# A change to a kernel

A Trainium2 kernel in Tile for eight cores. Each change is traced through the code before it is run; then its result is given, and at the end why.

## The inputs

From the reference program:

~~~python
D_MODEL = 1024
BATCH = 1
SEQ = 512
DEPTH = 1
HEAD_DIM = 64
N_Q_HEADS = D_MODEL // HEAD_DIM
N_KV_HEADS = N_Q_HEADS // 4
D_CONV = D_MODEL
CONV_WIDTH = 3
WINDOW = 128
BLOCK = 128
D_FF = ((8 * D_MODEL // 3 + 127) // 128) * 128
EPS = 1e-6
SPLITS = [D_CONV, D_CONV, D_CONV,
          N_Q_HEADS * HEAD_DIM, N_KV_HEADS * HEAD_DIM, N_KV_HEADS * HEAD_DIM,
          D_MODEL, D_MODEL]
D_IN = sum(SPLITS)
kernel_name = "hybrid_gated_conv_swa_encoder_block"
_drawn_inputs = setup_float32
def setup_float32(seed: int = 0) -> dict:
    key = jax.random.key(0)
    ks = jax.random.split(key, 16)
    nrm = jax.random.normal
    f32 = jnp.float32
    L, D = DEPTH, D_MODEL
    return {
        "x": nrm(ks[0], (BATCH, SEQ, D), f32),
        "c": nrm(ks[1], (BATCH, D), f32),
        "w_ada": nrm(ks[2], (L, D, 6 * D), f32) * (0.5 * D ** -0.5),
        "b_ada": nrm(ks[3], (L, 6 * D), f32) * 0.01,
        "norm1_gain": 1.0 + 0.02 * nrm(ks[4], (L, D), f32),
        "w_in": nrm(ks[5], (L, D, D_IN), f32) * D ** -0.5,
        "conv_w": nrm(ks[6], (L, CONV_WIDTH, D_CONV), f32) * CONV_WIDTH ** -0.5,
        "q_gain": 1.0 + 0.02 * nrm(ks[7], (L, HEAD_DIM), f32),
        "k_gain": 1.0 + 0.02 * nrm(ks[8], (L, HEAD_DIM), f32),
        "sink": 0.5 * nrm(ks[9], (L, N_Q_HEADS), f32),
        "w_o": nrm(ks[10], (L, D, D), f32) * D ** -0.5,
        "norm2_gain": 1.0 + 0.02 * nrm(ks[11], (L, D), f32),
        "w_up": nrm(ks[12], (L, D, 2 * D_FF), f32) * D ** -0.5,
        "ffn_conv_w": nrm(ks[13], (L, CONV_WIDTH, D_FF), f32) * CONV_WIDTH ** -0.5,
        "ffn_conv_b": 0.01 * nrm(ks[14], (L, D_FF), f32),
        "w_down": nrm(ks[15], (L, D_FF, D), f32) * D_FF ** -0.5,
    }
def setup_float32(seed=0):
    import zlib
    import numpy as np
    out = dict(_drawn_inputs(seed))
    spreads = {}
    factors = {'b_ada': 4.606,
     'norm1_gain': 7.692,
     'q_gain': 200.0,
     'k_gain': 200.0,
     'sink': 8.0,
     'norm2_gain': 64.0,
     'ffn_conv_b': 200.0}
    for name, (base, spread) in spreads.items():
        noise = np.random.default_rng([zlib.crc32(name.encode()), seed]).standard_normal(out[name].shape)
        drawn = base * np.exp(spread * noise) if base else spread * noise
        out[name] = __import__('jax').numpy.asarray(drawn.astype(out[name].dtype))
    for name, factor in factors.items():
        out[name] = (out[name] * factor).astype(out[name].dtype)
    return out
def setup_inputs():
    return {k: jnp.asarray(v).astype(jnp.bfloat16) for k, v in setup_float32(0).items()}
~~~

## The kernel

This version passes the check below.

~~~python
import numpy as np
import ml_dtypes
from concourse import mybir
import concourse.bass as bass
ALL = ("core_a", "core_b", "hbm")
def input_shard_spec():
    return {
        "conv_w": (None, None, ALL),
        "sink": (None, ALL),
        "ffn_conv_w": (None, None, ALL),
        "ffn_conv_b": (None, ALL),
    }
def kernel(tc, ins, outs):
    nc = tc.nc
    bf = mybir.dt.bfloat16
    f32 = mybir.dt.float32
    A = mybir.AluOpType
    F = mybir.ActivationFunctionType
    EPS = 1e-6
    G8 = [list(range(8))]
    x, w_ada, w_in = ins["x"][0], ins["w_ada"][0], ins["w_in"][0]
    w_o, w_up, w_down = ins["w_o"][0], ins["w_up"][0], ins["w_down"][0]
    out = outs[0][0]
    q = np.arange(128)[:, None]
    j = np.arange(384)[None, :]
    dist = np.abs(q + 128 - j)
    nd = np.where(dist <= 128, -dist.astype(np.float32), np.float32(-1e32))
    sel = np.zeros((128, 128), np.float32)
    sel[0:64, 0:64] = sel[0:64, 64:128] = np.eye(64)
    cst_d = nc.inline_tensor(np.concatenate([np.eye(128, dtype=np.float32), sel, nd], 1).astype(ml_dtypes.bfloat16), name="cst")
    slopes = (2.0 ** (-8.0 * np.arange(1, 17) / 16)).astype(np.float32).reshape(8, 2)
    half = np.repeat([[1.0, 0.0], [0.0, 1.0]], 4, axis=0).astype(np.float32)
    sl_d = nc.inline_tensor(np.concatenate([slopes, half], 1), name="slopes")
    def after(inst, dep):
        tc.add_manual_dep(inst.ins, dep.ins.name,
                          mybir.DependencyInfo(mybir.DependencyClass.Sync, mybir.DependencyReason.DATA),
                          reason="keep the DMA queues free for the exchange")
    with tc.sbuf_pool(name="sb", bufs=1) as P, tc.psum_pool(name="ps", bufs=1) as PS, \
            tc.sbuf_pool(name="wk", bufs=2) as W:
        def bank(tag, shape=(128, 512), dt=f32):
            return PS.tile(list(shape), dt, name=tag, tag=tag, bufs={"mm": 3, "sc": 2, "pT": 1, "oT": 1, "sm": 1}[tag])
        mod1 = P.tile([128, 8, 2], f32, name="mod1")
        mod2 = P.tile([128, 8, 4], f32, name="mod2")
        zr = P.tile([128, 8, 128], bf, name="zr")
        hp = [P.tile([128, 8, 128], bf, name=f"hp{i}") for i in range(4)]
        sqr = P.tile([128, 8, 128], bf, name="sqr")
        actr = [P.tile([128, 8, 128], bf, name=f"actr{i}") for i in range(3)]
        fing = [P.tile([128, 8, 256], bf, name=f"fing{i}") for i in range(2)]
        bufs = [mod1, mod2, zr, sqr] + hp + actr + fing
        with tc.collective(replica_groups=G8, sems=13, shared_outs=[b[:] for b in bufs]) as cc, \
                tc.manual_schedule():
            sem = iter(cc.sems)
            def send(dst, src, how, pattern):
                s = next(sem)
                inc = cc.remote_dma_broadcast_einops(dst[:], src, remote_sem=s, **{how: pattern})
                trig = cc.last_trigger
                cc.wait_inc(s, inc, acquire=[dst[:]])
                return trig
            ld = nc.sync.dma_start
            gd = nc.gpsimd.dma_start
            xt = [P.tile([128, 1024], bf, name=f"xt{t}", tag=f"xtam{t}") for t in range(4)]
            prA = P.tile([8, 128], bf, name="prA")
            prN = P.tile([16, 128], bf, name="prN")
            prQ = P.tile([8, 128], bf, name="prQ")
            prB = P.tile([32, 128], bf, name="prB")
            nc.vector.memset(prB[:], 0.0)
            cst = P.tile([128, 640], bf, name="cst_sb")
            ident, sel2, negd = cst[:, 0:128], cst[0:64, 128:256], cst[:, 256:640]
            wada1 = P.tile([128, 8, 256], bf, name="wada1")
            nc.scalar.preload_act_table_set("natural_log_exp_and_others")
            nc.scalar.dma_start(out=prA[0:8, :], in_=ins["c"][0].rearrange("(k p) -> k p", p=128))
            for t in range(2):
                ld(out=xt[t][:], in_=x[t * 128:(t + 1) * 128, :])
            nc.scalar.dma_start(out=cst[:, 0:256], in_=cst_d[:, 0:256])
            pid = nc.sync.partition_id()
            ld(out=prN[8:10, :], in_=ins["b_ada"][0, bass.ds(pid * 256, 256)].rearrange("(k p) -> k p", p=128))
            ld(out=wada1[:], in_=w_ada[:, bass.ds(pid * 256, 256)].rearrange("(k p) c -> p k c", p=128))
            nc.scalar.dma_start(out=prN[0:8, :], in_=ins["norm1_gain"][0].rearrange("(k p) -> k p", p=128))
            for t in range(2, 4):
                ld(out=xt[t][:], in_=x[t * 128:(t + 1) * 128, :])
            sinkb = P.tile([128, 2], bf, name="sinkb")
            slp = P.tile([128, 4], f32, name="slp")
            for i, nm in enumerate(("q_gain", "k_gain")):
                gd(out=prQ[i:i + 1, :].rearrange("p (h c) -> p h c", h=2), in_=ins[nm][0:1, :].unsqueeze(1).to_broadcast([1, 2, 64]))
            gd(out=prQ[2:5, :], in_=ins["conv_w"][0])
            gd(out=sinkb[:], in_=ins["sink"][0:1, :].to_broadcast([128, 2]))
            pidg = nc.gpsimd.partition_id()
            gd(out=prB[8:12, :], in_=ins["b_ada"][0, bass.ds(pidg * 512 + 2048, 512)].rearrange("(k p) -> k p", p=128))
            gd(out=prB[0:4, :], in_=ins["norm2_gain"][0, bass.ds((pidg // 4) * 512, 512)].rearrange("(k p) -> k p", p=128))
            gd(out=slp[:], in_=sl_d[bass.ds(pidg, 1), :].to_broadcast([128, 4]))
            for jj in range(3):
                n = 128 if jj < 2 else 96
                gd(out=prB[12 + 3 * jj:15 + 3 * jj, 0:n], in_=ins["ffn_conv_w"][0, :, 128 * jj:128 * jj + n])
            gd(out=prB[21:23, :], in_=ins["ffn_conv_b"][0, 0:256].rearrange("(k p) -> k p", p=128))
            gd(out=prB[23:24, 0:96], in_=ins["ffn_conv_b"][0:1, 256:352])
            SEC = {"q": 3072, "cc": 1024, "cu": 2048, "cb": 0, "ga": 4608, "gb": 5632}
            win = {}
            def load_win(nm):
                win[nm] = P.tile([128, 8, 128], bf, name="w_" + nm)
                return ld(out=win[nm][:], in_=w_in[:, bass.ds(pid * 128 + SEC[nm], 128)].rearrange("(k p) c -> p k c", p=128))
            load_win("q")
            ld(out=cst[:, 256:640], in_=cst_d[:, 256:640])
            eps = P.tile([128, 1], f32, name="eps")
            nc.vector.memset(eps[:], EPS)
            ones = P.tile([128, 512], bf, name="ones")
            nc.vector.memset(ones[:], 1.0)
            oblk = P.tile([128, 128], bf, name="oblk")
            nc.vector.memset(oblk[:], 0.0)
            nc.vector.memset(oblk[0:64, 0:64], 1.0)
            nc.vector.memset(oblk[64:128, 64:128], 1.0)
            wps = bank("sm")
            for _ in range(7):
                nc.tensor.matmul(wps[:], lhsT=ones[:, 0:128], rhs=ones[:], start=True, stop=True)
            xT = P.tile([128, 8, 512], bf, name="xT")
            ss = P.tile([128, 8], f32, name="ss")
            rs = P.tile([128, 4], f32, name="rs")
            def sq_act(t):
                sq = W.tile([128, 512], bf, name="sqa")
                nc.scalar.activation(sq[:], xt[t][:, 0:512], F.Square, accum_out=ss[:, 2 * t:2 * t + 1])
            def sq_dve(t):
                sq = W.tile([128, 512], bf, name="sqv")
                nc.vector.tensor_tensor_reduce(sq[:], xt[t][:, 512:1024], xt[t][:, 512:1024], 1.0, 0.0, A.mult, A.add, ss[:, 2 * t + 1:2 * t + 2])
            def rstd1(t):
                nc.vector.tensor_tensor(ss[:, 2 * t:2 * t + 1], ss[:, 2 * t:2 * t + 1], ss[:, 2 * t + 1:2 * t + 2], op=A.add)
                nc.scalar.activation(rs[:, t:t + 1], ss[:, 2 * t:2 * t + 1], F.Ln, scale=1.0 / 1024, bias=eps[:])
                nc.scalar.activation(rs[:, t:t + 1], rs[:, t:t + 1], F.Exp, scale=-0.5)
            def norm(t):
                xn = W.tile([128, 1024], bf, name="xn")
                nc.vector.tensor_scalar(xn[:], xt[t][:], rs[:, t:t + 1], None, op0=A.mult)
                tp = (bank("mm", (128, 4, 128), bf), bank(("pT", "oT")[t % 2], (128, 4, 128), bf))
                for k in range(8):
                    nc.tensor.transpose(tp[k // 4][:, k % 4, :], xn[:, k * 128:(k + 1) * 128], ident)
                return tp
            def evac(t, tp):
                nc.vector.tensor_copy(xT[:, 0:4, t * 128:(t + 1) * 128], tp[0][:])
                nc.scalar.copy(xT[:, 4:8, t * 128:(t + 1) * 128], tp[1][:])
            def warm(k):
                wps = bank("sm")
                for _ in range(k):
                    nc.tensor.matmul(wps[:], lhsT=ones[:, 0:128], rhs=ones[:], start=True, stop=True)
            def matvec(wt, n, bada, name, tag="sc"):
                ps = bank(tag)
                for jj in range(n):
                    for k in range(8):
                        nc.tensor.matmul(ps[:, jj:jj + 1], lhsT=wt[:, k, jj * 128:(jj + 1) * 128], rhs=cact[:, k:k + 1],
                                         start=(k == 0), stop=(k == 7))
                ms = P.tile([128, n], f32, name=name)
                return ms, nc.vector.tensor_tensor(ms[:], ps[:, 0:n], bada, op=A.add)
            prAT = P.tile([128, 18], f32, name="prAT")
            cact = P.tile([128, 8], bf, name="cact")
            pps = bank("sc", (128, 32), bf)
            nc.tensor.transpose(pps[:, 0:8], prA[:], cst[0:8, 0:8])
            pn = bank("sc", (128, 32), bf)
            nc.tensor.transpose(pn[:, 0:10], prN[0:10, :], cst[0:10, 0:10])
            sq_act(0)
            sq_dve(0)
            sq_act(1)
            rstd1(0)
            nc.vector.tensor_copy(prAT[:, 0:8], pps[:, 0:8])
            ce = P.tile([128, 8], f32, name="ce")
            nc.scalar.activation(ce[:], prAT[:, 0:8], F.Exp, scale=-1.0)
            sq_dve(1)
            nc.vector.tensor_copy(prAT[:, 8:18], pn[:, 0:10])
            nc.vector.tensor_scalar(ce[:], ce[:], 1.0, None, op0=A.add)
            nc.vector.reciprocal(ce[:], ce[:])
            nc.vector.tensor_tensor(cact[:], ce[:], prAT[:, 0:8], op=A.mult)
            rstd1(1)
            tp0 = norm(0)
            ms1, ms1_op = matvec(wada1, 2, prAT[:, 16:18], "ms1")
            t_mod1 = send(mod1, ms1[:], "repeat", "R p f -> S p R f")
            tp1 = norm(1)
            sq_dve(2)
            nc.scalar.copy(xT[:, 4:8, 0:128], tp0[1][:])
            sq_act(2)
            rstd1(2)
            nc.vector.tensor_copy(xT[:, 0:4, 0:128], tp0[0][:])
            sq_dve(3)
            sq_act(3)
            warm(3)
            tp2 = norm(2)
            rstd1(3)
            evac(1, tp1)
            warm(2)
            tp3 = norm(3)
            evac(2, tp2)
            warm(2)
            evac(3, tp3)
            kvo = (pid // 2) * 64
            wkv = P.tile([128, 8, 2, 64], bf, name="w_kv")
            for r in range(2):
                d = ld(out=wkv[:, :, r, :], in_=w_in[:, bass.ds(kvo + 4096 + 256 * r, 64)].rearrange("(k p) c -> p k c", p=128))
                after(d, ms1_op)
            for nm in ("gb", "cc", "cu", "ga", "cb"):
                load_win(nm)
            wada2 = P.tile([128, 8, 512], bf, name="wada2")
            ld(out=wada2[:], in_=w_ada[:, bass.ds(pid * 512 + 2048, 512)].rearrange("(k p) c -> p k c", p=128))
            half_c = (pid // 4) * 512
            xo = P.tile([128, 512], bf, name="xo")
            ld(out=xo[:], in_=x[bass.ds((pid % 4) * 128, 128), bass.ds(half_c, 512)])
            wo = P.tile([128, 8, 512], bf, name="wo")
            for i in range(2):
                ld(out=wo[:, 4 * i:4 * i + 4, :], in_=w_o[i * 512:(i + 1) * 512, bass.ds(half_c, 512)].rearrange("(k p) c -> p k c", p=128))
            wua = P.tile([128, 8, 352], bf, name="wua")
            wug = P.tile([128, 8, 352], bf, name="wug")
            for wt, o in ((wua, 0), (wug, 2816)):
                for i in range(2):
                    ld(out=wt[:, 4 * i:4 * i + 4, :], in_=w_up[i * 512:(i + 1) * 512, bass.ds(pid * 352 + o, 352)].rearrange("(k p) c -> p k c", p=128))
            wd = [P.tile([128, 8, 512], bf, name=f"wd{i}") for i in range(3)]
            wdv = w_down.rearrange("(r f) c -> f r c", r=8)
            chunks = []
            for jj in range(3):
                n = 128 if jj < 2 else 96
                for r in range(0, 8, 2):
                    d = ld(out=wd[jj][:n, r:r + 2, :], in_=wdv[jj * 128:jj * 128 + n, r:r + 2, bass.ds(half_c, 512)])
                    if len(chunks) > 2:
                        after(d, chunks[-3])
                    chunks.append(d)
            m1 = mod1[:].rearrange("p r j -> p (r j)")
            a1 = P.tile([128, 8], f32, name="a1")
            nc.vector.scalar_tensor_tensor(a1[:], m1[:, 8:16], 1.0, prAT[:, 8:16], op0=A.add, op1=A.mult)
            hT = xT
            for k in range(8):
                if k in (2, 5):
                    nc.scalar.activation(hT[:, k, :], xT[:, k, :], F.Identity, scale=a1[:, k:k + 1], bias=m1[:, k:k + 1])
                else:
                    nc.vector.tensor_scalar(hT[:, k, :], xT[:, k, :], a1[:, k:k + 1], m1[:, k:k + 1], op0=A.mult, op1=A.add)
            def proj_mm(ps, lhs, ks=range(8)):
                for k in ks:
                    nc.tensor.matmul(ps[:], lhsT=lhs(k), rhs=hT[:, k, :], start=(k == 0), stop=(k == 7))
            def wl(nm):
                return lambda k: win[nm][:, k, :]
            ppq = bank("pT", (128, 32), bf)
            nc.tensor.transpose(ppq[:, 0:5], prQ[0:5, :], cst[0:5, 0:5])
            prQT = P.tile([128, 5], f32, name="prQT")
            nc.vector.tensor_copy(prQT[:], ppq[:, 0:5])
            cwf = prQT[:, 2:5]
            qkg = P.tile([128, 1], f32, name="qkg")
            nc.vector.scalar_tensor_tensor(qkg[:], prQT[:, 0:1], 0.125, prQT[:, 1:2], op0=A.mult, op1=A.mult)
            nsink = P.tile([128, 2], f32, name="nsink")
            nc.vector.tensor_scalar(nsink[:], sinkb[:], -1.0, None, op0=A.mult)
            bias = P.tile([128, 2, 384], f32, name="bias")
            for h in range(2):
                nc.vector.tensor_scalar(bias[:, h, :], negd, slp[:, h:h + 1], None, op0=A.mult)
            sbs = {}
            for n in range(3):
                w = 384 if n else 256
                sbs[n] = P.tile([128, 2, 385], f32, name=f"sbs{n}")
                nc.gpsimd.tensor_copy(sbs[n][:, :, w], nsink[:])
            sbs[3] = sbs[0]
            qps = bank("mm")
            proj_mm(qps, wl("q"))
            sqq = W.tile([128, 512], bf, name="sqt")
            nc.scalar.activation(sqq[:], qps[:], F.Square)
            kps = bank("mm")
            kvl = lambda k: wkv[:, k, :, :]
            proj_mm(kps, kvl, range(0, 3))
            qss = bank("sc")
            nc.tensor.matmul(qss[:], lhsT=oblk[:], rhs=sqq[:], start=True, stop=True)
            proj_mm(kps, kvl, range(3, 8))
            def rstd(pss):
                r = W.tile([128, 512], f32, name="rqk")
                nc.scalar.activation(r[:], pss[:], F.Ln, scale=1.0 / 64, bias=eps[:])
                nc.scalar.activation(r[:], r[:], F.Exp, scale=-0.5)
                return r
            rq = rstd(qss)
            sqk = W.tile([128, 512], bf, name="sqt")
            nc.scalar.activation(sqk[0:64, :], kps[0:64, :], F.Square)
            kvs = P.tile([128, 512], bf, name="kvs")
            nc.vector.tensor_copy(kvs[:], kps[:])
            qn = P.tile([128, 512], bf, name="qn")
            nc.vector.scalar_tensor_tensor(qn[:], qps[:], qkg[:], rq[:], op0=A.mult, op1=A.mult)
            gbp = bank("mm")
            proj_mm(gbp, wl("gb"), range(0, 2))
            kss = bank("sc")
            nc.tensor.matmul(kss[:], lhsT=ones[0:64, 0:128], rhs=sqk[0:64, :], start=True, stop=True)
            proj_mm(gbp, wl("gb"), range(2, 4))
            kd = bank("sc")
            nc.tensor.matmul(kd[:], lhsT=sel2, rhs=kvs[0:64, :], start=True, stop=True)
            vps = bank("pT", (128, 4, 64), bf)
            for t in range(4):
                nc.tensor.transpose(vps[:, t, :], kvs[64:128, t * 128:(t + 1) * 128], cst[64:128, 64:128])
            proj_mm(gbp, wl("gb"), range(4, 8))
            rk = rstd(kss)
            nc.scalar.preload_act_table(F.Tanh)
            vt = P.tile([128, 4, 64], bf, name="vt")
            nc.vector.tensor_copy(vt[:], vps[:])
            kn = P.tile([128, 512], bf, name="kn")
            nc.vector.tensor_tensor(kn[:], kd[:], rk[:], op=A.mult)
            st = {}
            def scores(n):
                k0, k1 = max(0, n - 1), min(3, n + 1)
                nk = k1 - k0 + 1
                w = nk * 128
                off = (k0 - (n - 1)) * 128
                m = W.tile([128, 2], f32, name="m")
                den = W.tile([128, 2], f32, name="den")
                p = W.tile([128, 2, 386], bf, name="p")
                for h in range(2):
                    sc = bank("sc")
                    nc.tensor.matmul(sc[:, 0:w], lhsT=qn[64 * h:64 * h + 64, n * 128:(n + 1) * 128],
                                     rhs=kn[64 * h:64 * h + 64, k0 * 128:k0 * 128 + w], start=True, stop=True)
                    nc.vector.tensor_tensor_reduce(sbs[n][:, h, 0:w], sc[:, 0:w], bias[:, h, off:off + w], -1.0,
                                                   nsink[:, h:h + 1], A.add, A.min, m[:, h:h + 1])
                st[n] = (k0, nk, p, den, m)
            def exps(n):
                k0, nk, p, den, m = st[n]
                w = nk * 128
                for h in range(2):
                    nc.scalar.activation(p[:, h, 0:w + 1], sbs[n][:, h, 0:w + 1], F.Exp, scale=-1.0, bias=m[:, h:h + 1], accum_out=den[:, h:h + 1])
            def pscale(n):
                k0, nk, p, den, m = st[n]
                nc.vector.reciprocal(den[:], den[:])
                for h in range(2):
                    nc.vector.tensor_scalar(p[:, h, 0:nk * 128], p[:, h, 0:nk * 128], den[:, h:h + 1], None, op0=A.mult)
            def ptrans(n):
                k0, nk, p, den, m = st[n]
                pT = bank("pT", (128, 2, 3, 128), bf)
                pTs = W.tile([128, 2, 3, 128], bf, name="pTs")
                for h in range(2):
                    for kb in range(nk):
                        nc.tensor.transpose(pT[:, h, kb, :], p[:, h, kb * 128:(kb + 1) * 128], ident)
                st[n] = (k0, nk, pTs, pT)
            def pcopy(n):
                k0, nk, pTs, pT = st[n]
                nc.scalar.copy(pTs[:, :, 0:nk, :], pT[:, :, 0:nk, :])
            z = P.tile([128, 2, 512], bf, name="z")
            z1 = P.tile([128, 512], f32, name="z1")
            z2 = P.tile([128, 512], f32, name="z2")
            tb = P.tile([128, 512], f32, name="tb")
            def pv(n):
                k0, nk, pTs, _ = st[n]
                oT = bank("oT", (128, 128))
                for h in range(2):
                    for kb in range(nk):
                        nc.tensor.matmul(oT[64 * h:64 * h + 64, :], lhsT=vt[:, k0 + kb, :],
                                         rhs=pTs[:, h, kb, :], start=(kb == 0), stop=(kb == nk - 1))
                st[n] = oT
            def gate(n):
                sl = slice(n * 128, (n + 1) * 128)
                nc.vector.scalar_tensor_tensor(z2[:, sl], tb[:, sl], 1.0, st[n][:], op0=A.add, op1=A.mult)
            nc.scalar.activation(tb[:], gbp[:], F.Tanh, scale=0.5)
            ccp, cup, gap, cbp = bank("mm"), None, None, None
            proj_mm(ccp, wl("cc"), range(0, 2))
            ppb = bank("sm", (128, 32), bf)
            nc.tensor.transpose(ppb[:, 0:24], prB[0:24, :], cst[0:24, 0:24])
            scores(0)
            exps(0)
            prBT = P.tile([128, 24], f32, name="prBT")
            nc.vector.tensor_copy(prBT[:], ppb[:, 0:24])
            g2n = prBT[:, 0:4]
            fcw = lambda n, tap, jj: prBT[0:n, 12 + 3 * jj + tap:13 + 3 * jj + tap]
            fcb = lambda n, jj: prBT[0:n, 21 + jj:22 + jj]
            proj_mm(ccp, wl("cc"), range(2, 6))
            scores(1)
            exps(1)
            proj_mm(ccp, wl("cc"), range(6, 8))
            pscale(0)
            cup = bank("mm")
            proj_mm(cup, wl("cu"), range(0, 3))
            scores(2)
            ptrans(0)
            pcopy(0)
            exps(2)
            ccs = P.tile([128, 512], f32, name="ccs")
            nc.scalar.copy(ccs[:], ccp[:])
            proj_mm(cup, wl("cu"), range(3, 6))
            pscale(1)
            pv(0)
            scores(3)
            proj_mm(cup, wl("cu"), range(6, 8))
            ptrans(1)
            pcopy(1)
            exps(3)
            gate(0)
            pscale(2)
            ms2, _ = matvec(wada2, 4, prBT[:, 8:12], "ms2", "sm")
            t_m2 = send(mod2, ms2[:], "repeat", "R p f -> S p R f")
            xop = bank("sm", (128, 4, 128), bf)
            for k in range(4):
                nc.tensor.transpose(xop[:, k, :], xo[:, k * 128:(k + 1) * 128], ident)
            xoT = P.tile([128, 4, 128], f32, name="xoT", tag="w_q")
            nc.scalar.copy(xoT[:], xop[:])
            gap = bank("mm")
            proj_mm(gap, wl("ga"), range(0, 3))
            pv(1)
            ptrans(2)
            u = P.tile([128, 512], f32, name="u")
            nc.vector.tensor_tensor(u[:], cup[:], ccs[:], op=A.mult)
            cv = P.tile([128, 512], f32, name="cv")
            nc.scalar.activation(cv[:], u[:], F.Copy, scale=cwf[:, 1:2])
            pcopy(2)
            gate(1)
            pscale(3)
            proj_mm(gap, wl("ga"), range(3, 8))
            pv(2)
            ptrans(3)
            nc.vector.scalar_tensor_tensor(cv[:, 1:512], u[:, 0:511], cwf[:, 0:1], cv[:, 1:512], op0=A.mult, op1=A.add)
            nc.vector.scalar_tensor_tensor(cv[:, 0:511], u[:, 1:512], cwf[:, 2:3], cv[:, 0:511], op0=A.mult, op1=A.add)
            gate(2)
            ta = P.tile([128, 512], f32, name="ta")
            nc.scalar.activation(ta[:], gap[:], F.Tanh, scale=0.5)
            pcopy(3)
            wv_ = P.tile([128, 512], f32, name="wv_", tag="ccs")
            nc.vector.scalar_tensor_tensor(wv_[:], ta[:], 1.0, cv[:], op0=A.add, op1=A.mult)
            cbs = []
            for i in range(2):
                cbp = bank("mm", (128, 256))
                for k in range(8):
                    nc.tensor.matmul(cbp[:], lhsT=win["cb"][:, k, :], rhs=hT[:, k, i * 256:i * 256 + 256], start=(k == 0), stop=(k == 7))
                    if i == 0 and k == 3:
                        pv(3)
                        gate(3)
                cbs.append(cbp)
            warm(4)
            m2 = mod2[:].rearrange("p r j -> p (r j)")
            sh2 = P.tile([128, 8], bf, name="sh2")
            nc.vector.tensor_copy(sh2[:], m2[:, 8:16])
            m2h = m2.rearrange("p (s h b) -> p s h b", s=4, h=2)
            mo = P.tile([128, 4, 4], f32, name="mo")
            nc.vector.tensor_scalar(mo[:], m2h[:, :, 0, :], slp[:, 2:3], None, op0=A.mult)
            nc.vector.scalar_tensor_tensor(mo[:], m2h[:, :, 1, :], slp[:, 3:4], mo[:], op0=A.mult, op1=A.add)
            g1h = P.tile([128, 4], f32, name="g1h")
            nc.vector.tensor_scalar(g1h[:], mo[:, 0, :], 0.5, None, op0=A.mult)
            a2 = P.tile([128, 4], f32, name="a2")
            nc.vector.scalar_tensor_tensor(a2[:], mo[:, 2, :], 1.0, g2n, op0=A.add, op1=A.mult)
            g1a = P.tile([128, 4], f32, name="g1a")
            nc.vector.tensor_tensor(g1a[:], g1h[:], a2[:], op=A.mult)
            xoa = P.tile([128, 4, 128], f32, name="xoa", tag="w_kv")
            nc.gpsimd.tensor_tensor(xoa[:], xoT[:], a2[:].unsqueeze(2).to_broadcast([128, 4, 128]), op=A.mult)
            for i in range(2):
                sl = slice(i * 256, i * 256 + 256)
                nc.vector.tensor_tensor(z1[:, sl], cbs[i][:], wv_[:, sl], op=A.mult)
                nc.vector.tensor_tensor(z[:, 0, sl], z1[:, sl], z2[:, sl], op=A.add)
                nc.scalar.copy(z[:, 1, sl], z[:, 0, sl])
            t_z = send(zr, z[:].rearrange("p d (g t) -> p (d g) t", g=4), "rearrange", "R p S t -> S p R t")
            nc.scalar.preload_act_table_set("natural_log_exp_and_others")
            NB = [128, 128, 96]
            shp = bank("sm")
            for gi, wt in ((0, wua), (1, wug)):
                for jj in range(3):
                    n = NB[jj]
                    for k in range(8):
                        nc.tensor.matmul(shp[0:n, gi * 3 + jj:gi * 3 + jj + 1], lhsT=wt[:, k, jj * 128:jj * 128 + n], rhs=sh2[:, k:k + 1],
                                         start=(k == 0), stop=(k == 7))
            x1 = P.tile([128, 4, 128], f32, name="x1", tag="w_gb")
            sq1 = P.tile([128, 4, 128], f32, name="sq1")
            sqb = P.tile([128, 128], bf, name="sqb")
            yps = []
            for b in range(4):
                yp = bank(("mm", "mm", "mm", "pT")[b], (128, 128))
                for r in range(8):
                    nc.tensor.matmul(yp[:], lhsT=wo[:, r, b * 128:(b + 1) * 128], rhs=zr[:, r, :], start=(r == 0), stop=(r == 7))
                hs = P.tile([128, 128], bf, name=f"hs{b}")
                nc.vector.scalar_tensor_tensor(hs[:], yp[:], g1a[:, b:b + 1], xoa[:, b, :], op0=A.mult, op1=A.add)
                send(hp[b], hs[:], "repeat", "R p t -> S p R t")
                nc.vector.scalar_tensor_tensor(x1[:, b, :], yp[:], g1h[:, b:b + 1], xoT[:, b, :], op0=A.mult, op1=A.add)
                nc.scalar.activation(sq1[:, b, :], x1[:, b, :], F.Square)
            nc.vector.tensor_tensor(sq1[:, 0, :], sq1[:, 0, :], sq1[:, 1, :], op=A.add)
            nc.vector.tensor_tensor(sq1[:, 0, :], sq1[:, 0, :], sq1[:, 2, :], op=A.add)
            nc.vector.tensor_tensor(sqb[:], sq1[:, 0, :], sq1[:, 3, :], op=A.add)
            send(sqr, sqb[:], "repeat", "R p t -> S p R t")
            shb = P.tile([128, 6], f32, name="shb")
            for c0, c1, n in ((0, 2, 128), (2, 3, 96), (3, 5, 128), (5, 6, 96)):
                nc.vector.tensor_copy(shb[0:n, c0:c1], shp[0:n, c0:c1])
            bt = P.tile([128, 3], f32, name="bt")
            am = [P.tile([128, 514], f32, name=f"am{jj}", tag=f"xtam{jj}") for jj in range(3)]
            for jj in range(3):
                n = NB[jj]
                nc.vector.tensor_tensor(bt[0:n, jj:jj + 1], fcw(n, 0, jj), fcw(n, 1, jj), op=A.add)
                nc.vector.tensor_tensor(bt[0:n, jj:jj + 1], bt[0:n, jj:jj + 1], fcw(n, 2, jj), op=A.add)
                nc.vector.tensor_tensor(bt[0:n, jj:jj + 1], bt[0:n, jj:jj + 1], shb[0:n, jj:jj + 1], op=A.mult)
                nc.vector.tensor_tensor(bt[0:n, jj:jj + 1], bt[0:n, jj:jj + 1], fcb(n, jj), op=A.add)
                nc.vector.tensor_scalar(am[jj][0:n, 0:1], shb[0:n, jj:jj + 1], -1.0, None, op0=A.mult)
                nc.vector.tensor_scalar(am[jj][0:n, 513:514], shb[0:n, jj:jj + 1], -1.0, None, op0=A.mult)
            NB = [128, 128, 96]
            KS = (0, 4, 1, 5, 2, 6, 3, 7)
            def up_mm(ps, wt, jj, ks):
                n = NB[jj]
                for k in ks:
                    nc.tensor.matmul(ps[0:n, :], lhsT=wt[:, k, jj * 128:jj * 128 + n], rhs=hp[k % 4][:, 4 * (k // 4):4 * (k // 4) + 4, :],
                                     start=(k == KS[0]), stop=(k == KS[-1]))
            r2f = P.tile([128, 512], f32, name="r2f")
            gl, at = {}, {}
            def a_mul(ps, jj):
                n = NB[jj]
                nc.vector.tensor_tensor(am[jj][0:n, 1:513], ps[0:n, :], r2f[0:n, :], op=A.mult)
            ats, t2s = {}, {}
            def a_tap(jj, dve=False):
                n = NB[jj]
                ats[jj] = P.tile([128, 512], f32, name=f"at{jj}", tag=("z1", "z2", "ta")[jj])
                t2s[jj] = P.tile([128, 512], f32, name=f"t2{jj}", tag=("w_cc", "w_cu", "w_ga")[jj])
                nc.scalar.activation(ats[jj][0:n, :], am[jj][0:n, 1:513], F.Identity, scale=fcw(n, 1, jj), bias=bt[0:n, jj:jj + 1])
                if dve:
                    nc.vector.scalar_tensor_tensor(ats[jj][0:n, :], am[jj][0:n, 2:514], fcw(n, 2, jj), ats[jj][0:n, :], op0=A.mult, op1=A.add)
                    return
                nc.scalar.activation(t2s[jj][0:n, :], am[jj][0:n, 2:514], F.Copy, scale=fcw(n, 2, jj))
                nc.gpsimd.tensor_tensor(ats[jj][0:n, :], ats[jj][0:n, :], t2s[jj][0:n, :], op=A.add)
            def a_gelu(jj):
                n = NB[jj]
                nc.vector.scalar_tensor_tensor(ats[jj][0:n, :], am[jj][0:n, 0:512], fcw(n, 0, jj), ats[jj][0:n, :], op0=A.mult, op1=A.add)
                gl[jj] = P.tile([128, 512], f32, name=f"gl{jj}", tag=("u", "cv", "tb")[jj])
                nc.scalar.activation(gl[jj][0:n, :], ats[jj][0:n, :], F.Gelu_apprx_tanh)
            act = [P.tile([128, 2, 512], bf, name=f"act{i}") for i in range(3)]
            nc.gpsimd.memset(act[2][96:128, :, :], 0.0)
            def g_post(ps, jj):
                n = NB[jj]
                gm = W.tile([128, 512], f32, name="gm", tag="rqk")
                nc.vector.tensor_tensor(gm[0:n, :], ps[0:n, :], r2f[0:n, :], op=A.mult)
                for i in range(2):
                    sl = slice(i * 256, i * 256 + 256)
                    nc.vector.scalar_tensor_tensor(act[jj][0:n, 0, sl], gm[0:n, sl], shb[0:n, 3 + jj:4 + jj], gl[jj][0:n, sl], op0=A.add, op1=A.mult)
                    nc.scalar.copy(act[jj][0:n, 1, sl], act[jj][0:n, 0, sl])
                return send(actr[jj], act[jj][:].rearrange("p d (g t) -> p (d g) t", g=4), "rearrange", "R p S t -> S p R t")
            ap = [bank("mm") for _ in range(3)]
            for i in range(4):
                for jj in range(3):
                    up_mm(ap[jj], wua, jj, KS[2 * i:2 * i + 2])
            g0, g1 = bank("sc"), bank("sc")
            up_mm(g0, wug, 0, KS[0:2])
            ssp = bank("oT")
            for i in range(2):
                nc.tensor.matmul(ssp[:], lhsT=ones[:, 0:128], rhs=sqr[:, 4 * i:4 * i + 4, :], start=(i == 0), stop=(i == 1))
            nc.scalar.activation(r2f[:], ssp[:], F.Ln, scale=1.0 / 1024, bias=eps[:])
            nc.scalar.activation(r2f[:], r2f[:], F.Exp, scale=-0.5)
            nc.scalar.preload_act_table(F.Gelu_apprx_tanh)
            up_mm(g0, wug, 0, KS[2:8])
            up_mm(g1, wug, 1, KS)
            a_mul(ap[0], 0)
            a_mul(ap[1], 1)
            a_mul(ap[2], 2)
            a_tap(0, True)
            a_tap(1)
            a_gelu(0)
            g_post(g0, 0)
            a_tap(2)
            a_gelu(1)
            g_post(g1, 1)
            a_gelu(2)
            g2p = bank("mm")
            up_mm(g2p, wug, 2, KS)
            g_post(g2p, 2)
            def down(tag, jj, ps=None, bs=range(4)):
                ps = bank(tag, (128, 4, 128)) if ps is None else ps
                n = NB[jj]
                for b in bs:
                    for r in range(8):
                        nc.tensor.matmul(ps[:, b, :], lhsT=wd[jj][0:n, r, b * 128:(b + 1) * 128], rhs=actr[jj][0:n, r, :],
                                         start=(r == 0), stop=(r == 7))
                return ps
            def down_add(ps, dst, bs=range(4)):
                for b in bs:
                    nc.vector.scalar_tensor_tensor(dst[:, b, :], ps[:, b, :], mo[:, 3, b:b + 1], x1[:, b, :], op0=A.mult, op1=A.add)
            x2 = P.tile([128, 4, 128], bf, name="x2")
            def finish(ps, i):
                down_add(ps, x2, (2 * i, 2 * i + 1))
                fp = bank("pT", (128, 2, 128), bf)
                for b in range(2):
                    nc.tensor.transpose(fp[:, b, :], x2[:, 2 * i + b, :], ident)
                fin = P.tile([128, 256], bf, name=f"fin{i}")
                nc.vector.tensor_copy(fin[:], fp[:].rearrange("p i c -> p (i c)"))
                send(fing[i], fin[:], "repeat", "R p f -> S p R f")
                for d in range(2):
                    c0 = d * 512 + i * 256
                    ld(out=out[:, c0:c0 + 256].rearrange("(g t) c -> t g c", g=4), in_=fing[i][:, 4 * d:4 * d + 4, :])
            for jj in range(2):
                down_add(down("mm", jj), x1)
            e0 = down("sc", 2, bs=(0, 1))
            e1 = down("sm", 2, bs=(2, 3))
            finish(e0, 0)
            finish(e1, 1)
~~~

## The check

Each version is built for the chip and then run in the instruction-level simulator with its race detector on. The run must end, and the outputs must be finite and agree with the reference within bounds. A version can fail by a data race, a semaphore race, a deadlock, NaN or inf, wrong values, a read of memory that it has not written, or a refusal by the build. The simulator fills memory that was never written with NaN and refuses most reads of bytes that still belong to an earlier tile. Tile gives a tile its slot at its first write; tiles of one tag take their slots in the order in which the code first writes them, while other ready work may be reordered; a deadlock over slots is found when the kernel is built.

## Change 1, to the kernel above

~~~diff
--- before.py
+++ after.py
@@ -120,22 +120,26 @@
             def sq_dve(t):
                 sq = W.tile([128, 512], bf, name="sqv")
                 nc.vector.tensor_tensor_reduce(sq[:], xt[t][:, 512:1024], xt[t][:, 512:1024], 1.0, 0.0, A.mult, A.add, ss[:, 2 * t + 1:2 * t + 2])
+            def ssum(t):
+                nc.vector.tensor_tensor(ss[:, 2 * t:2 * t + 1], ss[:, 2 * t:2 * t + 1], ss[:, 2 * t + 1:2 * t + 2], op=A.add)
             def rstd1(t):
-                nc.vector.tensor_tensor(ss[:, 2 * t:2 * t + 1], ss[:, 2 * t:2 * t + 1], ss[:, 2 * t + 1:2 * t + 2], op=A.add)
                 nc.scalar.activation(rs[:, t:t + 1], ss[:, 2 * t:2 * t + 1], F.Ln, scale=1.0 / 1024, bias=eps[:])
                 nc.scalar.activation(rs[:, t:t + 1], rs[:, t:t + 1], F.Exp, scale=-0.5)
-            def norm(t):
+            def xnorm(t):
                 xn = W.tile([128, 1024], bf, name="xn")
                 nc.vector.tensor_scalar(xn[:], xt[t][:], rs[:, t:t + 1], None, op0=A.mult)
+                return xn
+            def xtrans(t, xn):
                 tp = (bank("mm", (128, 4, 128), bf), bank(("pT", "oT")[t % 2], (128, 4, 128), bf))
                 for k in range(8):
                     nc.tensor.transpose(tp[k // 4][:, k % 4, :], xn[:, k * 128:(k + 1) * 128], ident)
                 return tp
-            def evac(t, tp):
+            def evac_v(t, tp):
                 nc.vector.tensor_copy(xT[:, 0:4, t * 128:(t + 1) * 128], tp[0][:])
+            def evac_s(t, tp):
                 nc.scalar.copy(xT[:, 4:8, t * 128:(t + 1) * 128], tp[1][:])
-            def warm(k):
-                wps = bank("sm")
+            def warm(k, tag="sm"):
+                wps = bank(tag)
                 for _ in range(k):
                     nc.tensor.matmul(wps[:], lhsT=ones[:, 0:128], rhs=ones[:], start=True, stop=True)
             def matvec(wt, n, bada, name, tag="sc"):
@@ -155,6 +159,7 @@
             sq_act(0)
             sq_dve(0)
             sq_act(1)
+            ssum(0)
             rstd1(0)
             nc.vector.tensor_copy(prAT[:, 0:8], pps[:, 0:8])
             ce = P.tile([128, 8], f32, name="ce")
@@ -164,27 +169,34 @@
             nc.vector.tensor_scalar(ce[:], ce[:], 1.0, None, op0=A.add)
             nc.vector.reciprocal(ce[:], ce[:])
             nc.vector.tensor_tensor(cact[:], ce[:], prAT[:, 0:8], op=A.mult)
+            ssum(1)
             rstd1(1)
-            tp0 = norm(0)
+            tp0 = xtrans(0, xnorm(0))
+            xn1 = xnorm(1)
+            sq_dve(2)
             ms1, ms1_op = matvec(wada1, 2, prAT[:, 16:18], "ms1")
             t_mod1 = send(mod1, ms1[:], "repeat", "R p f -> S p R f")
-            tp1 = norm(1)
-            sq_dve(2)
-            nc.scalar.copy(xT[:, 4:8, 0:128], tp0[1][:])
+            tp1 = xtrans(1, xn1)
+            evac_s(0, tp0)
             sq_act(2)
+            ssum(2)
             rstd1(2)
-            nc.vector.tensor_copy(xT[:, 0:4, 0:128], tp0[0][:])
+            evac_v(0, tp0)
+            sq_act(3)
             sq_dve(3)
-            sq_act(3)
             warm(3)
-            tp2 = norm(2)
+            tp2 = xtrans(2, xnorm(2))
+            ssum(3)
             rstd1(3)
-            evac(1, tp1)
+            evac_s(1, tp1)
+            evac_v(1, tp1)
+            warm(1)
+            tp3 = xtrans(3, xnorm(3))
+            evac_v(2, tp2)
+            evac_s(2, tp2)
             warm(2)
-            tp3 = norm(3)
-            evac(2, tp2)
-            warm(2)
-            evac(3, tp3)
+            evac_v(3, tp3)
+            evac_s(3, tp3)
             kvo = (pid // 2) * 64
             wkv = P.tile([128, 8, 2, 64], bf, name="w_kv")
             for r in range(2):
@@ -220,7 +232,7 @@
             nc.vector.scalar_tensor_tensor(a1[:], m1[:, 8:16], 1.0, prAT[:, 8:16], op0=A.add, op1=A.mult)
             hT = xT
             for k in range(8):
-                if k in (2, 5):
+                if k in (6, 7):
                     nc.scalar.activation(hT[:, k, :], xT[:, k, :], F.Identity, scale=a1[:, k:k + 1], bias=m1[:, k:k + 1])
                 else:
                     nc.vector.tensor_scalar(hT[:, k, :], xT[:, k, :], a1[:, k:k + 1], m1[:, k:k + 1], op0=A.mult, op1=A.add)
@@ -442,6 +454,7 @@
                     for k in range(8):
                         nc.tensor.matmul(shp[0:n, gi * 3 + jj:gi * 3 + jj + 1], lhsT=wt[:, k, jj * 128:jj * 128 + n], rhs=sh2[:, k:k + 1],
                                          start=(k == 0), stop=(k == 7))
+            warm(4, "sc")
             x1 = P.tile([128, 4, 128], f32, name="x1", tag="w_gb")
             sq1 = P.tile([128, 4, 128], f32, name="sq1")
             sqb = P.tile([128, 128], bf, name="sqb")
@@ -455,15 +468,18 @@
                 send(hp[b], hs[:], "repeat", "R p t -> S p R t")
                 nc.vector.scalar_tensor_tensor(x1[:, b, :], yp[:], g1h[:, b:b + 1], xoT[:, b, :], op0=A.mult, op1=A.add)
                 nc.scalar.activation(sq1[:, b, :], x1[:, b, :], F.Square)
-            nc.vector.tensor_tensor(sq1[:, 0, :], sq1[:, 0, :], sq1[:, 1, :], op=A.add)
-            nc.vector.tensor_tensor(sq1[:, 0, :], sq1[:, 0, :], sq1[:, 2, :], op=A.add)
+                if b > 1:
+                    nc.vector.tensor_tensor(sq1[:, 0, :], sq1[:, 0, :], sq1[:, b - 1, :], op=A.add)
             nc.vector.tensor_tensor(sqb[:], sq1[:, 0, :], sq1[:, 3, :], op=A.add)
             send(sqr, sqb[:], "repeat", "R p t -> S p R t")
             shb = P.tile([128, 6], f32, name="shb")
             for c0, c1, n in ((0, 2, 128), (2, 3, 96), (3, 5, 128), (5, 6, 96)):
                 nc.vector.tensor_copy(shb[0:n, c0:c1], shp[0:n, c0:c1])
             bt = P.tile([128, 3], f32, name="bt")
-            am = [P.tile([128, 514], f32, name=f"am{jj}", tag=f"xtam{jj}") for jj in range(3)]
+            am = [P.tile([128, 514], f32 if jj else bf, name=f"am{jj}", tag=f"xtam{jj}") for jj in range(3)]
+            dg = P.tile([128, 3, 128], bf, name="dg")
+            for tap in range(3):
+                nc.gpsimd.tensor_scalar(dg[:, tap, :], ident, fcw(128, tap, 0), None, op0=A.mult)
             for jj in range(3):
                 n = NB[jj]
                 nc.vector.tensor_tensor(bt[0:n, jj:jj + 1], fcw(n, 0, jj), fcw(n, 1, jj), op=A.add)
@@ -515,24 +531,28 @@
             for i in range(4):
                 for jj in range(3):
                     up_mm(ap[jj], wua, jj, KS[2 * i:2 * i + 2])
+                if i == 2:
+                    ssp = bank("oT")
+                    for d in range(2):
+                        nc.tensor.matmul(ssp[:], lhsT=ones[:, 0:128], rhs=sqr[:, 4 * d:4 * d + 4, :], start=(d == 0), stop=(d == 1))
+                    nc.scalar.activation(r2f[:], ssp[:], F.Ln, scale=1.0 / 1024, bias=eps[:])
+                    nc.scalar.activation(r2f[:], r2f[:], F.Exp, scale=-0.5)
+                    nc.scalar.preload_act_table(F.Gelu_apprx_tanh)
             g0, g1 = bank("sc"), bank("sc")
-            up_mm(g0, wug, 0, KS[0:2])
-            ssp = bank("oT")
-            for i in range(2):
-                nc.tensor.matmul(ssp[:], lhsT=ones[:, 0:128], rhs=sqr[:, 4 * i:4 * i + 4, :], start=(i == 0), stop=(i == 1))
-            nc.scalar.activation(r2f[:], ssp[:], F.Ln, scale=1.0 / 1024, bias=eps[:])
-            nc.scalar.activation(r2f[:], r2f[:], F.Exp, scale=-0.5)
-            nc.scalar.preload_act_table(F.Gelu_apprx_tanh)
-            up_mm(g0, wug, 0, KS[2:8])
-            up_mm(g1, wug, 1, KS)
+            up_mm(g0, wug, 0, KS)
             a_mul(ap[0], 0)
             a_mul(ap[1], 1)
             a_mul(ap[2], 2)
-            a_tap(0, True)
             a_tap(1)
-            a_gelu(0)
+            up_mm(g1, wug, 1, KS[0:4])
+            cps = bank("oT")
+            for tap in range(3):
+                nc.tensor.matmul(cps[:], lhsT=dg[:, tap, :], rhs=am[0][:, tap:tap + 512], start=(tap == 0), stop=(tap == 2))
+            gl[0] = P.tile([128, 512], f32, name="gl0", tag="u")
+            nc.scalar.activation(gl[0][:], cps[:], F.Gelu_apprx_tanh, bias=bt[:, 0:1])
+            up_mm(g1, wug, 1, KS[4:8])
+            a_tap(2)
             g_post(g0, 0)
-            a_tap(2)
             a_gelu(1)
             g_post(g1, 1)
             a_gelu(2)
~~~

### Trace

1. Hunks in diff order.
   - `rstd1` splits into `ssum` (DVE) and `rstd1` (ACT). `norm` splits into `xnorm` (W tag `xn`) and `xtrans` (tags `mm`, `pT`/`oT`). `evac` splits into `evac_v` and `evac_s`. `warm` gains a tag.
   - The norm1 sequence is reordered: `xnorm(1)` and `sq_dve(2)` move ahead of `matvec`, and the warm and evacuation calls move.
   - The modulation of `hT` uses ACT for k in (6, 7) instead of (2, 5).
   - `warm(4, "sc")` is added before the output projection.
   - The `sq1` sums move into the loop over b.
   - `am[0]` becomes bf16, and `dg` [128,3,128] bf16 is filled on GpSimd.
   - `ssp`, `r2f` and the Gelu preload move into the `ap` loop at i == 2.
   - The block-0 conv becomes three matmuls into `cps` (tag `oT`), with Gelu reading PSUM.

2. Does each `ssum` run before its `rstd1`, with both halves written? The calls are `ssum(0); rstd1(0)`, then `ssum(1)`, `ssum(2)`, `ssum(3)`. For t=0, `sq_act(0)` and `sq_dve(0)` precede. For t=2, `sq_dve(2)` now stands before `matvec` and `sq_act(2)` just before `ssum(2)`. For t=3, `sq_act(3)`, `sq_dve(3)` and then `ssum(3)` follow `xtrans(2, xnorm(2))`. All columns of `ss` have a writer first, so `rs` is right for each t.

3. Can the new order make engines wait in a circle? On DVE: `xnorm(0)`, `xnorm(1)`, `sq_dve(2)`, the `ms1` add, `ssum(2)`, `evac_v(0)`, `sq_dve(3)`, `xnorm(2)`, `ssum(3)`, `evac_v(1)`, `xnorm(3)`.
   - `sq_dve(2)` waits for the load of `xt[2]`, issued on the sync queue with no edge to `ms1_op`; only the `wkv` loads carry `after(d, ms1_op)`.
   - `ssum(2)` waits for ACT's `sq_act(2)`, which follows `evac_s(0)`, which needs PE's `xtrans(0)`, which needs `xnorm(0)`.
   - Every edge points back in program order, so no cycle forms.

4. Slots in that stretch. `xn` has 2 slots: xn0 and xn1 fill them, xn2 takes xn0's after `xtrans(0)`, and xn3 takes xn1's after `xtrans(1)`. `mm` has 3: tp0, tp1 and tp2 fill them, and tp3 needs tp0's, freed by `evac_v(0)`. `pT` goes to tp0, then to tp2 after `evac_s(0)`; `oT` goes to tp1, then to tp3 after `evac_s(1)`, which precedes `xtrans(3)` in the text. `matvec` takes a third `sc` tile, after the `prAT` copy of `pps`. Each release stands earlier in the code than its taker.

5. Is `xT` complete under new evacuation names? `evac_v` writes rows 0:4 and `evac_s` rows 4:8 for t = 0, 1, 2, 3, both called for each t, so all 512 columns of all 8 blocks are written. In modulation, k=0..5 go to DVE and 6, 7 to ACT; k=4 and 5 are DVE in-place writes over ACT-written data, a tracked dependency. The formula `scale=a1, bias=m1` matches the DVE form.

6. `warm(4, "sc")`: the previous `sc` tiles come from `scores(3)`, read by `tensor_tensor_reduce` into `sbs[3]`. Those reads feed `exps(3)`, `ptrans(3)`, `pv(3)` and then `z`, all before this point, so the slot frees. The later `g0, g1` need two slots; the warm tile has only PE writers and is released after them. No accumulation group is open in that bank, while `shp` sits in `sm`. That closes it.

7. Sum of squares. At b=2: `sq1[0] += sq1[1]`. At b=3: `sq1[0] += sq1[2]`. After the loop: `sqb = sq1[0] + sq1[3]`. All four terms are counted once. At b=2 DVE waits on ACT's square of b=1, which depends on an earlier DVE `x1` write; no cycle.

8. `am[0]` in bf16: 514 × 2 = 1028 bytes inside the `xtam0` slot, where `xt[0]` needs 2048. Its first write is the column 0 write, long after the last read of `xt[0]` in `xnorm(0)`. Columns 0 and 513 come from `shb`, and 1:513 from `a_mul(ap[0], 0)`; 1 + 512 + 1 = 514, all written. The tap slices read 0:512, 1:513 and 2:514, inside the tile.

9. `dg`: `nc.gpsimd.tensor_scalar(dg[:, tap, :], ident, fcw(128, tap, 0), ...)`. The operands `cst`, `prBT` and `dg` are all SBUF, so the GpSimd rule against PSUM holds. `fcw(128, tap, 0)` is `prBT[0:128, 12+tap:13+tap]`, from `prB` rows 12..14 filled over 128 columns. `prBT` is copied during the scores phase. `dg` adds 768 bytes per partition; summing the tile list gives about 186,100 bytes against roughly 212,900 usable, so space is ample.

10. Does the matmul compute the old conv? The Trainium skill's TensorE page gives `lhsT.T @ rhs`; with a diagonal, `cps[c,t] = Σ_tap fcw[c,tap]·am[c,t+tap]`. The old code paired tap 0 with 0:512, tap 1 with 1:513, tap 2 with 2:514, plus bias `bt`. The same, with `bias=bt[:, 0:1]` in the Gelu. `bt[:,0:1]` is written for n=128. The weights were bf16 inputs, so `dg` is exact; only `am[0]` gains one rounding, of the size `hs` and `act` already undergo. A bf16 slice starting at element 1 is two bytes off, which the skill's SBUF page allows as element alignment.

11. PSUM for `ssp` and `cps`: both use `oT`, one slot. `cps` takes it after ACT's Ln reads `ssp`; its matmuls need `am[0]`, made by DVE from `r2f`, which is after that Ln anyway. At i == 2 the `ap` groups are open in three `mm` banks; `ssp` is in another bank, so its `start` cannot clear their bits. Similarly `g1` is open in `sc` while `cps` runs in `oT`; its last part starts at KS[4] without `start` and ends at KS[7] with `stop`.

12. Could `ssp` at i == 2 block the PE forever? It waits for `sqr`, sent from `sqb`, which DVE/ACT work computes after the `yp` matmuls already issued. The remaining `hp[3]` matmuls follow. ACT's order is Ln, Exp, preload, `a_tap(1)`, Gelu on `cps`, `a_tap(2)`, then `g_post(g0, 0)`. `a_mul(ap[0..2])` needs `ap` finished, which is ahead of `cps` on PE. No reverse edge appears.

13. `gl[0]` now comes from tag `u`, last read by the `cv` taps; `g_post(g0, 0)` reads it after the Gelu. `ats[0]` and `t2s[0]` have no reader left. The order of `send` calls, hence of `cc.sems`, is unchanged: mod1, mod2, z, hp×4, sqr, three act, two fin, 13 in all.

14. Forecast: no fault was found. The riskiest new access is the `cps` matmul reading `am[0][:, tap:tap + 512]` in bf16; the two edge-column writes and `a_mul(ap[0], 0)` cover all 514 columns beforehand, and the diagonal sum reproduces the old taps. A small residual remains for the added bf16 rounding.

Verdict before the run: it passes the check (chance of passing: 89 in 100).

### Result

The version passed the check.

## Why change 1 passed

A near version deadlocked:

~~~text
concourse.bass_interp.DeadlockException: Deadlock detected!
Tile sm_736 (needed by I-737, InstMatmult from kernel.py::144) is waiting for a slot of tag 'sm' (without tag= or offset=, a tile's tag is its name) of pool 'ps' (bufs=1); all of that tag's slots are held by sm_687.
If the tiles on a line above must be live at the same time, raise bufs= for their tag or give some of them another tag.
Core 0, ins I-738, InstMatmult from kernel.py::144 deadlocked waiting for instruction I-737, InstMatmult from kernel.py::144 to start in instruction I-738
[cut]
~~~

From that version to this one:

~~~diff
--- before.py
+++ after.py
@@ -139,6 +139,6 @@
             def evac_s(t, tp):
                 nc.scalar.copy(xT[:, 4:8, t * 128:(t + 1) * 128], tp[1][:])
-            def warm(k):
-                wps = bank("sm")
+            def warm(k, tag="sm"):
+                wps = bank(tag)
                 for _ in range(k):
                     nc.tensor.matmul(wps[:], lhsT=ones[:, 0:128], rhs=ones[:], start=True, stop=True)
@@ -455,5 +455,5 @@
                         nc.tensor.matmul(shp[0:n, gi * 3 + jj:gi * 3 + jj + 1], lhsT=wt[:, k, jj * 128:jj * 128 + n], rhs=sh2[:, k:k + 1],
                                          start=(k == 0), stop=(k == 7))
-            warm(4)
+            warm(4, "sc")
             x1 = P.tile([128, 4, 128], f32, name="x1", tag="w_gb")
             sq1 = P.tile([128, 4, 128], f32, name="sq1")
~~~

The easiest place to break is the added `warm(4, "sc")`. It stands on the PE queue between the matmuls into `shp` and the output projection.

`shp = bank("sm")` holds the only `sm` slot. Its last readers are the `nc.vector.tensor_copy(shb[0:n, c0:c1], shp[0:n, c0:c1])` lines, written after the loop over `b`. In that loop DVE's `hs` and `x1` lines need each `yp`, and PE issues the `yp` matmuls after the warm-up. A warm-up tile in `sm` would therefore wait for copies that wait for matmuls behind itself.

The near version, with `warm(4)` and `bank("sm")`, met this. The message says `sm_736` waits for a slot held by `sm_687`. The holder is likely `shp`, which the message does not name: 2 × 3 × 8 = 48 matmuls fit between the two numbers.

`wps = bank(tag)` with `"sc"` avoids this. `sc` has two slots, last used in `scores(3)`, whose readers come before `z` and the projection.

The rule, from the settled facts on slots and the message: a tile gets its slot at its first write, and a slot must be released by work that does not wait for that write. The near version gives no program; the chip is not run.

The trace in hindsight. Step 6 decided it: it traced the `sc` tiles of `scores(3)` to readers before the projection and noted that `shp` sits in `sm`. It weighed open accumulation groups there and did not spell out the slot cycle that `sm` would have made.

Step 2 is false: "`sq_act(3)`, `sq_dve(3)` and then `ssum(3)` follow `xtrans(2, xnorm(2))`". Only `ssum(3)` and `rstd1(3)` follow; `sq_act(3)` and `sq_dve(3)` stand before `warm(3)`, ahead of it. Both still precede `ssum(3)`.

The result settles the doubt about rounding `am[0]` to bf16 and the slot order of `oT`, for this check's inputs.

To carry over. When a warm-up or other filler matmul is added to an in-order PE queue, check who holds the slot of its PSUM tag, and whether that holder's last reader waits for matmuls queued behind the filler.
